# A change to a kernel

A Trainium2 kernel in raw Bass. Each change is traced through the code before it is run; then its result is given, and at the end why.

## The inputs

From the reference program:

~~~python
D_MODEL = 1024
BATCH = 1
SEQ = 512
DEPTH = 2
HEAD_DIM = 64
ROPE_DIM = HEAD_DIM // 4
ROPE_THETA = 500000.0
Q_BLOCK = 128
LN_EPS = 1e-5
DIFF_HEADS = 4
NSA_HEADS = 8
NSA_KV_HEADS = 2
NSA_CMP_LEN = 32
NSA_CMP_STRIDE = 16
NSA_CMP_HIDDEN = 256
NSA_SEL_LEN = 64
NSA_TOPK = 8
NSA_WINDOW = 512
NSA_Q_BLOCK = 64
NSA_N_BRANCH = 3
NSA_BIG = 1e4
NEG = -1e30
FOX_HEADS = D_MODEL // HEAD_DIM
FOX_WIDTH = FOX_HEADS * HEAD_DIM
D_FF = 4 * D_MODEL
ALPHA = (2 * DEPTH) ** 0.25
BETA = (8 * DEPTH) ** -0.25
N_EVEN = (DEPTH + 1) // 2
N_ODD = DEPTH // 2
DIFF_QK = DIFF_HEADS * 2 * HEAD_DIM
DIFF_V = DIFF_HEADS * 2 * HEAD_DIM
NSA_Q = NSA_HEADS * HEAD_DIM
NSA_KV = NSA_KV_HEADS * HEAD_DIM
EVEN_SPLITS = (DIFF_QK, DIFF_QK, DIFF_V, NSA_Q, NSA_KV, NSA_KV, NSA_KV, NSA_KV, NSA_KV, NSA_KV, NSA_HEADS * NSA_N_BRANCH)
EVEN_COLS = sum(EVEN_SPLITS)
EVEN_MIX = DIFF_V + NSA_Q
ODD_SPLITS = (FOX_WIDTH, FOX_WIDTH, FOX_WIDTH, FOX_HEADS)
ODD_COLS = sum(ODD_SPLITS)
DEPTH_2 = 1
def setup_inputs(seed=0):
    out = dict(first_inputs(seed))
    for name, value in second_inputs(seed + 1).items():
        if name != "x":
            out[name + "_2"] = value
    return out
def setup_inputs(seed=0):
    import zlib
    import numpy as np
    out = dict(_drawn_inputs(seed))
    spreads = {}
    factors = {'diff_subln': 23.651,
     'nsa_pe': 30.325,
     'nsa_cmp_b1': 56.516,
     'ctx_2': 8.0,
     'c_ctx_2': 8.0,
     'b_ada_2': 4.245,
     'ssd_conv_b_2': 8.0,
     'ssd_dt_bias_2': 3.251,
     'ssd_d_2': 35.161,
     'ssd_norm_w_2': 4.602,
     'pool_scale_2': 8.0,
     'ln1_b_2': 2.776,
     'ffn_conv_b_2': 8.0,
     'ln2_b_2': 2.852,
     'nsa_cmp_w1': 2.95}
    for name, (base, spread) in spreads.items():
        noise = np.random.default_rng([zlib.crc32(name.encode()), seed]).standard_normal(out[name].shape)
        drawn = base * np.exp(spread * noise) if base else spread * noise
        out[name] = __import__('jax').numpy.asarray(drawn.astype(out[name].dtype))
    for name, factor in factors.items():
        out[name] = (out[name] * factor).astype(out[name].dtype)
    return out
~~~

## The kernel

This version passes the check below. Parts that the changes do not touch are left out, as marked.

~~~python
import math
from contextlib import ExitStack
import numpy as np
import concourse.bass as bass
from concourse import mybir
F32 = mybir.dt.float32
F32R = mybir.dt.float32r
ALU = mybir.AluOpType
ACT = mybir.ActivationFunctionType
AX = mybir.AxisListType
P = 128
D = 1024
S = 512
TT = S // P
KT = D // P
# ... lines 16 to 18 left out
ALPHA = 4.0 ** 0.25
LN_EPS = 1e-5
BIG = 2.0 ** 100
N_CMP = 31
# ... lines 23 to 25 left out
ALPHA_2 = 2.0 ** 0.25
EPS_2 = 1e-6
# ... lines 28 to 30 left out
def shape_constants():
    half = 8
# ... lines 33 to 65 left out
    at, where = 0, {}
# ... lines 67 to 72 left out
    scale = 1.0 / math.sqrt(S * HD)
# ... lines 74 to 79 left out
        heads[h, h * P:(h + 1) * P] = 1
# ... lines 81 to 92 stand in the diff
    where = A["where"]
    st = Stages()
    st.add("x0", tr=8)
    st.add("proj0", quarters=24, act=24)
    st.add("cmp", quarters=8, act=4)
# ... lines 98 to 126 stand in the diff
    SMALL_INPUTS = 5 * 16
# ... lines 128 to 140 left out
    with ctx:
        def sb(name, shape):
            return ctx.enter_context(nc.sbuf_tensor(name + "_sb", shape, F32))
        def pb(name):
            return ctx.enter_context(nc.psum_tensor(name, [P, 512], F32))
        def sem(name):
            return ctx.enter_context(nc.semaphore(name))
        X = sb("X", [P, TT, D])
        with ExitStack() as overlay:
            Hh, Hl, Wh, Wl, XTh, XTl = (overlay.enter_context(nc.sbuf_tensor(name, shape, F32R)) for name, shape in (
# ... lines 151 to 153 left out
        SC = sb("SC", [P, 2, TT, S])
        PT = sb("PT", [P, TT, S])
        qb = sb("qb", [P, 2, S])
        kb = sb("kb", [P, 2, S])
        XT = sb("XT", [P, KT, S])
        ring = sb("ring", [P, 2, 4096])
        raw = ring[:, 1, :].rearrange("p (s q n) -> p s q n", s=2, q=2)
        QT, KTT = wide[:, 0:8, :], wide[:, 8:16, :]
        V = wide[:, 16:24, :].rearrange("p (t h) n -> p t (h n)", t=TT)
        O = wide[:, 24:32, :].rearrange("p (t h) n -> p t (h n)", t=TT)
        table = sb("table", [P, A["table"].shape[1]])
        cols = sb("cols", [P, A["cols"].shape[1]])
# ... lines 166 to 172 stand in the diff
        og = sb("og", [P, TT, P])
        lamrow = og[:, 0:2, :].rearrange("p a (b n) -> p a b n", b=2)
        KS4 = sb("KS4", [P, 4, S])
        KSW = KS4[0:HD, :, :].rearrange("p (a b) n -> p a b n", a=2)
        lam = sb("lam", [P, 8])
        subln = sb("subln", [P, P])
# ... lines 179 to 199 left out
        PC = SC[:, 0, 0:2, :].rearrange("p a b -> p (a b)")[:, 0:8 * TT * N_CMP].rearrange("p (h t n) -> p h t n", h=8, t=TT)
# ... lines 201 to 203 left out
        G = [pb(f"G{i}") for i in range(4)]
        TR = [pb(f"TR{i}") for i in range(2)]
        OB = [pb(f"OB{i}") for i in range(2)]
# ... lines 207 to 212 left out
        BANKS = [G, [TR[0], TR[1], OB[1], OB[0]]]
# ... lines 214 to 217 left out
        quarters = sem("slab_quarters_used")
        act_out = sem("psum_emptied_by_scalar")
        dve_out = sem("psum_emptied_by_vector")
# ... lines 221 to 224 left out
        rope_dve = sem("rope_vector_steps")
# ... lines 226 to 231 stand in the diff
        xt_hi = sem("xt_high_parts")
        hid_hi = sem("hidden_high_parts")
        hid_steps = sem("hidden_float32")
        hidden = sem("hidden_low_parts")
# ... lines 236 to 283 left out
        def high_split(act, stage, n, i=0, first=False):
# ... lines 285 to 289 left out
        def low_split(eng, tt_, stage, n, i=0):
# ... lines 291 to 293 left out
        def n_quarters(stage):
            return sum(a + b for a, b in PARTS[stage])
# ... lines 296 to 305 left out
        ctok = tiles(20, 24).rearrange("p (t n) -> p t n", t=2)
        XW = wide[:, 20:24, :]
        Hn = O
# ... lines 309 to 311 left out
        gbc = KS4[:, :, :].rearrange("p a b -> p (a b)")
# ... lines 313 to 318 left out
        DT, DA = CR[:, 0:768], CR[:, 768:1536]
        PTF = PT[0:16, :, :].rearrange("p a b -> p (a b)")
        CF, RV = PTF[:, 0:768], PTF[:, 768:1536]
# ... lines 322 to 433 left out
        def tensor_second(pe, stage_start, slab_wait, mlp_products, out_products):
            mm_, tr_ = nc.tensor.matmul, nc.tensor.transpose
            def by_feature(stage, src, n_tiles, ready):
                base = st(stage, "tr")
                ready()
                for b in range(KT):
                    if base + b >= 2:
                        pe.wait_ge(tr_out, base + b - 1)
                    for t in range(n_tiles):
                        m = tr_(TR[b % 2][:, t * P:(t + 1) * P], src[:, t, b * P:(b + 1) * P], ident)
                    m.then_inc(tr_ready, 1)
            for q in range(4):
                pe.wait_ge(s_two, V2.of(f"dgb{4 * q + 3}"))
                pe.wait_ge(ln_dve, st("ln_ctx", "ln"))
# ... lines 448 to 455 stand in the diff
            slab_wait(s0)
            for k in range(KT):
                m = mm_(G[2][0:16, 0:CTX], lhsT=slab(s0)[:, k, 0:16], rhs=CT[:, k, :], start=(k == 0), stop=(k == KT - 1))
            P2.do("dtc", m)
            for k in range(KT):
                m = mm_(G[0][0:16, :], lhsT=slab(s0)[:, k, 0:16], rhs=XT[:, k, :], start=(k == 0), stop=(k == KT - 1))
            m.then_inc(quarters, 4)
            for n in range(16):
                if n % 4 == 0:
                    slab_wait(s0 + 1 + n // 4)
# ... lines 466 to 557 left out
            for h in range(8):
# ... lines 559 to 565 left out
                for t in range(TT):
                    T_ = slice(t * P, (t + 1) * P)
# ... lines 568 to 573 left out
            for b in range(4):
# ... lines 575 to 577 left out
                    m = tr_(TR[b % 2][:, t * P:(t + 1) * P], Y[:, t, b * P:(b + 1) * P], ident)
# ... lines 579 to 590 stand in the diff
                for b in range(KT):
                    act.wait_ge(tr_ready, base + b + 1)
                    ac(dst[:, b, :], TR[b % 2][:, 0:n_tiles * P], ACT.Identity, scale=modc[:, scale0 + b:scale0 + b + 1],
                       bias=modc[:, shift0 + b:shift0 + b + 1]).then_inc(tr_out, 1)
# ... lines 595 to 603 stand in the diff
            A2.do("dtc", ac(DT[:, S:S + CTX], G[2][0:16, 0:CTX], ACT.Identity, bias=col("dt_bias", 0, 16)))
            act.wait_ge(quarters, q0 + 4)
            A2.do("dtl", ac(DT[:, 0:S], G[0][0:16, :], ACT.Identity, bias=col("dt_bias", 0, 16)))
# ... lines 607 to 612 left out
            for m in range(9):
                if m < 8:
                    act.wait_ge(quarters, q0 + 4 + m + 1)
# ... lines 616 to 669 left out
            for h in range(8):
# ... lines 671 to 676 left out
                for j in range(TT):
                    if j:
                        m = ac(M[:, j, 0:j * P], G[2 * (h % 2) + 1][:, 0:j * P], ACT.Exp, bias=ncs[:, j, 8 + h:9 + h])
                    if j < 3:
                        m = ac(M[:, j, (j + 1) * P:S], G[2 * (h % 2)][:, (j + 1) * P:S], ACT.Exp, bias=ncs[:, j, h:h + 1])
# ... lines 682 to 685 left out
            A2.do("ss", ac(ys[:, 2, :, :], ys[:, 0, :, :], ACT.Sqrt))
# ... lines 687 to 694 stand in the diff
                if b >= 2:
                    act.wait_ge(tr_out, base + b - 1)
                for dst, sem_ in ((act_buf[b % 2], x_val), (XTh[:, b, :], xt_hi)):
                    ac(dst, TR[b % 2][:, :], ACT.Identity, scale=modc[:, 32 + b:33 + b], bias=modc[:, 24 + b:25 + b]).then_inc(sem_, 1)
            first_splits("ffn2")
            n, u, q, a0, h = 0, 0, st("ffn2", "quarters"), st("ffn2", "act"), st("ffn2", "hidden")
            Q = SPLIT0["ffn2"]
# ... lines 702 to 724 left out
            def high_hidden(i, e):
                act.wait_ge(hid_steps, i * 2 + (h + u // 2 + e + 1))
                ac(hidden_tile(Hh, i, e), SUMS[2 * (e % 2)].unsqueeze(1), ACT.Copy).then_inc(hid_hi, 1)
            act.wait_ge(s_twog, G2.of("padz"))
            for up, down in PARTS["ffn2"]:
# ... lines 730 to 735 left out
                for j in range(down):
# ... lines 737 to 744 stand in the diff
            dve.wait_ge(ada_moved, 16)
            for n, c in enumerate((8, 32, 56)):
# ... lines 747 to 753 left out
            V2.do("bdz", nc.vector.memset(bd[:, :, :], 0.0))
# ... lines 755 to 762 stand in the diff
                    if k == m:
# ... lines 764 to 897 left out
            def gated_residual(x, ps, g, at, alpha=ALPHA_2):
                dve.wait_ge(dve_out, at + (st("out2", "dve") - 1))
                tt(out=ogf, in0=ps, in1=g, op=ALU.mult).then_inc(res_steps, 1)
# ... lines 901 to 912 stand in the diff
                dve.wait_ge(xt_hi, 16 + b + 1)
                tt(out=XTl[:, b, :], in0=act_buf[b % 2], in1=XTh[:, b, :], op=ALU.subtract).then_inc(tr_out, 1)
            a0, q0, h0, u = st("ffn2", "act"), st("ffn2", "quarters"), st("ffn2", "hidden"), 0
# ... lines 916 to 933 left out
            def low_hidden(i, e):
                dve.wait_ge(hid_hi, i * 2 + (h0 + u // 2 + e + 1))
                tt(out=hidden_tile(Hl, i, e), in0=SUMS[2 * (e % 2)].unsqueeze(1), in1=hidden_tile(Hh, i, e), op=ALU.subtract).then_inc(hidden, 1)
            def four_tiles(i, first=False):
                for pair in range(2):
# ... lines 939 to 941 left out
                    taps(i, pair, range(2, 5))
# ... lines 943 to 948 stand in the diff
                with dve.Fori(1, up // 4) as i:
                    four_tiles(i)
# ... lines 951 to 962 stand in the diff
            sp.dma_start(table[:, :], A["table"]).then_inc(s_const, 16)
# ... lines 964 to 966 left out
            def slabs(first, last, q0):
                with sp.Fori(0, (last - first) // 2) as i:
                    for e in range(2):
                        s = first + e
                        sp.wait_ge(quarters, i * 8 + (q0 + 4 * e - 4))
# ... lines 972 to 1039 left out
            sp.wait_ge(ln_dve, st.total["ln"])
            sp.dma_start(out.rearrange("o (t p) d -> p (o t) d", p=P), X[:, :, :]).then_inc(s_out, 16)
            sp.wait_ge(s_out, 16)
        @block.gpsimd
        def _(gp):
# ... lines 1045 to 1047 left out
                         .rearrange("p o (a b d) -> p (o a) b d", a=2, b=2)).then_inc(s_small_in, 16)
            gp.dma_start(subln[:, :], A["diff_subln"].partition_broadcast(P).rearrange("p o d -> p (o d)")).then_inc(s_small_in, 16)
# ... lines 1050 to 1056 stand in the diff
            gp.wait_ge(s_const, CONSTS)
            for r, (g, *_) in enumerate(ROPED0):
# ... lines 1059 to 1065 left out
            for j in range(2):
                for g in range(2):
                    src = KTT[g * HD:(g + 1) * HD, 4 + j, :]
# ... lines 1069 to 1103 left out
        PTS = [XT[:, 0:4, :], XT[:, 4:8, :]]
        TRS = [TR[0], TR[1], G[2], G[3]]
# ... lines 1106 to 1245 left out
        def _(pe):
# ... lines 1247 to 1255 left out
            def transposes(stage, src, ready):
                base = st(stage, "tr")
                for t in range(TT):
                    ready(t)
                    for h in range(2):
                        n = base + 2 * t + h
                        if n >= 2:
                            pe.wait_ge(tr_out, n - 1)
                        for b in range(4):
                            c = (4 * h + b) * P
                            mm = nc.tensor.transpose(TR[h][:, b * P:(b + 1) * P], src[:, t, c:c + P], ident)
                        mm.then_inc(tr_ready, 1)
# ... lines 1268 to 1287 left out
            def mlp_products(stage, tr_stage, ada=None):
                stage_start(stage)
                pe.wait_ge(tr_out, st(tr_stage, "tr") + 8)
                Q, a, v, h = SPLIT0[stage], st(stage, "act"), st(stage, "dve"), st(stage, "hidden")
                per = 2 if stage == "ffn2" else 1
                for part, (up, down) in enumerate(PARTS[stage]):
                    if part:
                        pe.wait_ge(dve_out, v + 4)
                    with pe.Fori(0, up // 4) as i:
                        for m in range(4):
                            pe.wait_ge(w_lo, i * 4 + (Q + m + 1))
# ... lines 1299 to 1302 left out
                        if ada is not None:
                            ada_sums(ada + part, i)
                    Q, a = Q + up, a + up
                    if ada is not None:
# ... lines 1307 to 1313 stand in the diff
                            pe.wait_ge(act_out, a)
                        w = [x[:, (Q + j) % 4, :].rearrange("p (k c) -> p k c", k=2) for x in (Wh, Wl)]
                        for k in range(2):
                            n = 2 * (j // 2) + k
                            pe.wait_ge(hidden, h + n + 1)
                            for t in range(TT):
                                T_ = slice(t * P, (t + 1) * P)
                                for x, (lh, wx) in enumerate(((Hh, w[0]), (Hh, w[1]), (Hl, w[0]))):
# ... lines 1322 to 1327 stand in the diff
            pe.wait_ge(tr_out, 8)
            roped = {g: r for r, (g, *_) in enumerate(ROPED0)}
# ... lines 1330 to 1337 left out
            for g in range(24):
# ... lines 1339 to 1342 left out
                kind, cols_, _ = GROUPS0[g]
                for k in range(KT):
                    w = slab(g // 4)[:, k, cols_[0]:cols_[1]]
                    if kind == "F":
                        mm = nc.tensor.matmul(G[g % 4][:, :], lhsT=w, rhs=XT[:, k, :], start=(k == 0), stop=(k == KT - 1))
# ... lines 1348 to 1388 left out
            for h in range(8):
# ... lines 1390 to 1392 left out
                for t in range(TT):
                    mm = nc.tensor.transpose(TR[h % 2][0:N_CMP, t * P:(t + 1) * P], PC[:, h, t, 0:N_CMP], ident)
# ... lines 1395 to 1398 left out
                for t in range(TT):
                    mm = nc.tensor.matmul(OB[h % 2][:, t * HD:(t + 1) * HD], lhsT=PT[0:N_CMP, h % 2, t * P:(t + 1) * P],
                                          rhs=vcc[:, h // 4, :], start=True, stop=True)
                mm.then_inc(s_smallp, 1)
# ... lines 1403 to 1406 left out
            pe_attend(pe, "nsa", 2, 8, HD, lambda i, j: qb[:, j % 2, :], lambda i, j: KSW[:, j % 2, j // 4, :],
# ... lines 1408 to 1416 stand in the diff
            for g in range(25):
                if g % 4 == 0:
                    slab_wait(s0 + g // 4)
# ... lines 1420 to 1422 left out
                for k in range(KT):
                    if g < 16:
                        mm = nc.tensor.matmul(G[g % 4][:, :], lhsT=sl[:, k, (g % 4) * P:(g % 4 + 1) * P], rhs=XT[:, k, :],
                                              start=(k == 0), stop=(k == KT - 1))
                    elif g < 24:
                        t = g % 4
                        mm = nc.tensor.matmul(G[t][:, :], lhsT=XT[:, k, t * P:(t + 1) * P], rhs=sl[:, k, :],
                                              start=(k == 0), stop=(k == KT - 1))
                    else:
                        mm = nc.tensor.matmul(G[0][0:16, :], lhsT=sl[:, k, 0:16], rhs=XT[:, k, :],
                                              start=(k == 0), stop=(k == KT - 1))
                mm.then_inc(quarters, 4 if g == 24 else 1)
            pe.wait_ge(act_out, a0 + 25)
            pe.wait_ge(tr_out, st("x2", "tr") + 8)
            pe.wait_ge(crow_in, 80)
            pe_attend(pe, "fox", 8, 2, HD + 2, lambda i, j: qb[:, j % 2, :], lambda i, j: kb[:, j % 2, :],
# ... lines 1439 to 1445 stand in the diff
        def _(act):
            def copies(stage):
                base = st(stage, "tr")
                for n in range(8):
                    act.wait_ge(tr_ready, base + n + 1)
# ... lines 1451 to 1459 stand in the diff
            def split_copies(stage):
                base = st(stage, "tr")
                for n in range(8):
                    act.wait_ge(tr_ready, base + n + 1)
# ... lines 1464 to 1514 left out
            nc.scalar.activation(PC[:, :, :, :], PC[:, :, :, :], ACT.Exp, scale=-1.0).then_inc(s_smalla, 1)
# ... lines 1516 to 1523 left out
            act.wait_ge(s_small, SMALL["rms"])
# ... lines 1525 to 1535 stand in the diff
                act.wait_ge(quarters, q0 + (g + 1 if g < 24 else 28))
                if g < 8:
                    o, i_, sc_ = KTT[:, g, :], G[g % 4][:, :], 1.0
                elif g < 16:
# ... lines 1540 to 1542 left out
                else:
                    o, i_ = crow[:, 0, :], G[0][0:16, :]
                    nc.scalar.activation(o, i_, ACT.Identity, bias=cols[0:16, 4:5]).then_inc(act_out, 1)
                    continue
                nc.scalar.activation(o, i_, ACT.Copy, scale=sc_).then_inc(act_out, 1)
            act.wait_ge(s_small, SMALL["fabs"])
            nc.scalar.activation(crow[:, 2, :], crow[:, 1, :], ACT.Exp, scale=-1.0).then_inc(s_smalla, 1)
            act.wait_ge(s_smalla, SMALLA["fexp"])
# ... lines 1551 to 1562 stand in the diff
            def step(ins, wait=True):
                small[0] += 1
                ins.then_inc(s_small, 1)
                if wait:
# ... lines 1567 to 1579 stand in the diff
                        dve.wait_ge(ada_in[(k // 2) % 2], j * 32 + 16 * (8 * part + k // 4 + 1))
# ... lines 1581 to 1585 left out
                    else:
                        dve.wait_ge(ada_steps, j * 8 + (32 * part + k))
                        nc.vector.scalar_tensor_tensor(out=ogf, in0=w, scalar=c, in1=ogf, op0=ALU.mult, op1=ALU.add).then_inc(ada_steps, 1)
            def ada_move(part, j, less=0):
                dve.wait_ge(ada_cols, j + (4 * part + 1 - less))
                at = 48 + 4 * part if isinstance(j, int) and j - less == 3 else j * 4 + (12 * part - 4 * less)
                dst, bias = ((x[:, bass.ds(at + o, 4)] if not isinstance(at, int) else x[:, at + o:at + o + 4]) for x, o in ((modc, 0), (cols2, 16)))
                nc.vector.tensor_tensor(out=dst, in0=OB[0][:, 0:4], in1=bias, op=ALU.add).then_inc(ada_moved, 1)
            def xt_low(stage, done):
                for n in range(8):
                    dve.wait_ge(xt_hi, done + n + 1)
                    t, h = n // 2, n % 2
# ... lines 1598 to 1603 stand in the diff
                def four(part, i):
                    if not (isinstance(i, int) and i == 0):
                        ada_move(part, i, 1)
                    for m in range(4):
# ... lines 1608 to 1612 left out
                        at = bass.ds(i * 4 + m, 1) if not isinstance(i, int) else slice(4 * i + m, 4 * i + m + 1)
# ... lines 1614 to 1618 left out
                for part, (up, down) in enumerate(PARTS[stage]):
                    four(ada + part, 0)
                    with dve.Fori(1, 3) as i:
                        four(ada + part, i)
                    four(ada + part, 3)
                    n, u = n + up, u + up
                    ada_move(ada + part, 3)
                    for j in range(down):
# ... lines 1627 to 1671 stand in the diff
            step(nc.vector.tensor_reduce(lam[:, 0:2], lamrow[:, :, 0, :], AX.X, ALU.add))
            mark("lam")
            step(nc.vector.tensor_scalar(subln[:, :], subln[:, :], 1.0 - LAM_INIT, None, ALU.mult))
            for r, (g, *dst) in enumerate(ROPED0):
                which, idx = dst
# ... lines 1677 to 1790 left out
            mark("mixed0")
# ... lines 1792 to 1794 left out
            step(nc.vector.tensor_scalar(cc, cc, 1.0, None, ALU.add))
# ... lines 1796 to 1806 stand in the diff
            mark("fabs")
# ... lines 1808 to 1810 left out
            step(nc.vector.tensor_tensor(out=crow[:, 0, :], in0=crow[:, 0, :], in1=crow[:, 1, :], op=ALU.subtract))
            step(nc.vector.tensor_tensor_scan(out=crow[:, 1, :], data0=crow[:, 0, :], data1=crow[:, 0, :], initial=0.0,
                                              op0=ALU.add, op1=ALU.bypass))
# ... lines 1814 to 1825 stand in the diff
    out = []
# ... lines 1827 to 1842 left out
def kernel(**inputs):
# ... lines 1844 to 1850 left out
        up, down = up_chunks(a["mlp_w_up"][i]), down_chunks(a["mlp_w_down"][i], ((0, 16), (16, 32)))
# ... lines 1852 to 1867 left out
    down = down_chunks(a["ffn_w_down_2"][0], ((0, 12), (12, 22)))
# ... lines 1869 to 1897 left out
    A = {n: nc.dram_tensor(n, v.shape, F32, kind="ExternalInput").ap() for n, v in arrays.items()}
    A["where"] = where
    A["crow"] = nc.dram_tensor("forget_rows", (16, 2, S), F32, kind="Internal").ap()
# ... lines 1901 to 1904 left out
~~~

## The check

Each version is built for the chip and then run in the instruction-level simulator with its race detector on. The run must end, and the outputs must be finite and agree with the reference within bounds. A version can fail by a data race, a semaphore race, a deadlock, NaN or inf, wrong values, a read of memory that it has not written, or a refusal by the build. The simulator fills memory that was never written with NaN and refuses most reads of bytes that still belong to an earlier tile.

## Change 1, to the kernel above

~~~diff
--- before.py
+++ after.py
@@ -81,12 +81,15 @@
     return table, where, dft_len, dft_ch, heads
 class Stages:
     def __init__(self):
-        self.total, self.base, self.before = {}, {}, {}
+        self.total, self.base, self.before, self.own = {}, {}, {}, {}
     def add(self, stage, **counts):
         self.before[stage] = dict(self.total)
         for what, n in counts.items():
             self.base[stage, what] = self.total.get(what, 0)
+            self.own[stage, what] = n
             self.total[what] = self.total.get(what, 0) + n
+    def total_until(self, stage, what, rest):
+        return self.base[stage, what] + self.own[stage, what] - rest
     def __call__(self, stage, what):
         return self.base[stage, what]
 def build(nc, A, out, debug=None):
@@ -98,29 +101,44 @@
     st.add("diff", units=8, loads=2)
     st.add("nsa", units=16, loads=1)
     st.add("mixed0", tr=8)
-    st.add("out0", quarters=8, dve=8, ln=26, std=1)
+    st.add("out0", quarters=8, dve=8, ln=32, std=4)
     st.add("x1", tr=8)
-    st.add("mlp0", quarters=64, act=32, hidden=32, dve=16, ln=26, std=1)
+    st.add("mlp0", quarters=64, act=32, hidden=32, dve=16, ln=32, std=4)
     st.add("x2", tr=8)
     st.add("proj1", quarters=28, act=25)
     st.add("fox", units=16)
     st.add("mixed1", tr=8)
-    st.add("out1", quarters=8, dve=8, ln=26, std=1)
+    st.add("out1", quarters=8, dve=8, ln=32, std=4)
     st.add("x3", tr=8)
-    st.add("mlp1", quarters=64, act=32, hidden=32, dve=16, ln=26, std=1)
-    st.add("ln_ctx", ln=10, std=1)
+    st.add("mlp1", quarters=64, act=32, hidden=32, dve=16, ln=32, std=4)
+    st.add("ln_ctx", ln=12, std=2)
     st.add("x_ctx", tr=8)
-    st.add("ln_x", ln=18, std=1)
+    st.add("ln_x", ln=24, std=4)
     st.add("x4", tr=8)
     st.add("w_in", quarters=20)
     st.add("dft", quarters=4)
-    st.add("out2", quarters=8, dve=8, ln=26, std=1)
-    st.add("ln_ffn", ln=18, std=1)
+    st.add("out2", quarters=8, dve=8, ln=56, std=8)
     st.add("x5", tr=8)
-    st.add("ffn2", quarters=66, act=44, hidden=22, dve=16, ln=26, std=1)
+    st.add("ffn2", quarters=66, act=44, hidden=22, dve=16, ln=32, std=4)
     SLAB = {}
     for stage, n in (("proj0", 6), ("cmp", 2), ("out0", 2), ("proj1", 7), ("out1", 2), ("w_in", 5), ("dft", 1), ("out2", 2)):
         SLAB[stage] = sum(n_ for _, n_ in SLAB.values()), n
+    PLAIN = ("s0", "s1", "ag", "ve", "rc", "nm")
+    FULL = PLAIN + ("ga", "bi")
+    LN_ORDER = {}
+    for stage in ("out0", "out1"):
+        LN_ORDER[stage] = [(op, t) for t in range(TT) for op in FULL]
+    LN_ORDER["out2"] = [(op, t) for t in range(TT) for op in FULL + tuple(op + "'" for op in PLAIN)]
+    for stage in ("mlp0", "mlp1", "ffn2"):
+        LN_ORDER[stage] = [(op, t) for t in range(TT + 1) for op, t in
+                           ([("nm", t - 1)] if t else []) + ([(op, t) for op in PLAIN[:5]] if t < TT else [])
+                           + ([("ga", t - 1), ("bi", t - 1)] if t else [])]
+    for stage, n in (("ln_ctx", 2), ("ln_x", TT)):
+        LN_ORDER[stage] = [(op, t) for t in range(n) for op in PLAIN[:2]] + [(op, t) for op in PLAIN[2:] for t in range(n)]
+    LN_PLACE = {(stage, *x): st(stage, "ln") + i + 1 for stage, order in LN_ORDER.items() for i, x in enumerate(order)}
+    for stage, order in LN_ORDER.items():
+        assert len(order) == {"out2": 56, "ln_ctx": 12, "ln_x": 24}.get(stage, 32)
+    NORMS = ("out0", "mlp0", "out1", "mlp1", "out2", "ffn2")
     PARTS = {"mlp0": ((16, 16), (16, 16)), "mlp1": ((16, 16), (16, 16)), "ffn2": ((24, 12), (20, 10))}
     SPLIT0 = {"mlp0": 0, "mlp1": 64, "ffn2": 128}
     CONSTS = 2 * 16
@@ -166,7 +184,7 @@
         rows = sb("rows", [P, 2, D])
         stat = sb("stat", [P, TT, 2, 6])
         agg = sb("agg", [P, TT, 2])
-        rstd = sb("rstd", [P, 3, TT])
+        rstd = sb("rstd", [P, 4, TT])
         mn = sb("mn", [P, 2, TT])
         sm = sb("sm", [P, 2, TT])
         rs = sb("rs", [P, 2, TT])
@@ -226,6 +244,8 @@
         gb_in = sem("gain_bias_in")
         ln_dve = sem("layer_norm_vector_steps")
         ln_std = sem("layer_norm_deviations")
+        ln_norm = sem("layer_norm_normalized")
+        down_done = sem("down_tiles_in_psum")
         raw_in = [sem("raw_even_in"), sem("raw_odd_in")]
         w_hi = sem("weight_high_parts")
         w_lo = sem("weight_low_parts")
@@ -448,8 +468,8 @@
                 for n in range(4):
                     m = mm_(G[q][:, n * P:(n + 1) * P], lhsT=ones[:, :], rhs=DGB(4 * q + n), start=True, stop=True)
                 P2.do(f"gb{q}", m)
-            by_feature("x_ctx", ctok, 2, lambda: pe.wait_ge(ln_dve, st("ln_ctx", "ln") + 10))
-            by_feature("x4", Hn, TT, lambda: pe.wait_ge(ln_dve, st("ln_x", "ln") + 18))
+            by_feature("x_ctx", ctok, 2, lambda: pe.wait_ge(ln_norm, st("ln_ctx", "std") + 2))
+            by_feature("x4", Hn, TT, lambda: pe.wait_ge(ln_norm, st("ln_x", "std") + 4))
             s0 = SLAB["w_in"][0]
             pe.wait_ge(tr_out, st("x4", "tr") + 8)
             pe.wait_ge(s_twoa, A2.of("gb3"))
@@ -579,12 +599,12 @@
                 P2.do(f"ym{b}", m)
             pe.wait_ge(s_twoa, A2.of("ym3"))
             out_products("out2", "x4")
-            by_feature("x5", Hn, TT, lambda: pe.wait_ge(ln_dve, st("ln_ffn", "ln") + 18))
+            by_feature("x5", Hn, TT, lambda: pe.wait_ge(ln_norm, st("out2", "std") + 8))
             mlp_products("ffn2", "x5")
         def hidden_tile(x, i, e):
             at = 2 * i + e if isinstance(i, int) else i * 2 + e if e >= 0 else (i - 1) * 2 + (e + 2)
             return x[:, at:at + 1, :] if isinstance(at, int) else x[:, bass.ds(at, 1), :]
-        def scalar_second(act, first_splits, deviation):
+        def scalar_second(act, first_splits, normalize):
             ac = nc.scalar.activation
             def modulated(stage, dst, n_tiles, scale0, shift0):
                 base = st(stage, "tr")
@@ -595,9 +615,9 @@
             for q in range(4):
                 act.wait_ge(s_twop, P2.of(f"gb{q}"))
                 A2.do(f"gb{q}", ac(gbc[:, q * 512:(q + 1) * 512], G[q][:, :], ACT.Copy))
-            deviation("ln_ctx", 8)
+            normalize("ln_ctx", ctok, ctok)
             modulated("x_ctx", CT, 2, 56, 48)
-            deviation("ln_x")
+            normalize("ln_x", X, Hn)
             modulated("x4", XT, TT, 8, 0)
             q0 = st("w_in", "quarters")
             act.wait_ge(s_twop, P2.of("dtc"))
@@ -687,8 +707,7 @@
             for b in range(4):
                 act.wait_ge(s_twop, P2.of(f"ym{b}"))
                 A2.do(f"ym{b}", ac(XT[:, b, :], TR[b % 2][:, :], ACT.Copy, scale=col("norm", b)))
-            deviation("out2")
-            deviation("ln_ffn")
+            normalize("out2", then=Hn)
             base, v = st("x5", "tr"), 0
             for b in range(KT):
                 act.wait_ge(tr_ready, base + b + 1)
@@ -737,8 +756,8 @@
                     if n + j + 3 < n_quarters("ffn2"):
                         high_split(act, "ffn2", n + j + 3)
                 n += down
-            deviation("ffn2")
-        def vector_second(dve, residual, layer_norm):
+            normalize("ffn2")
+        def vector_second(dve, down_wait, layer_norm):
             tt, ts, stt = nc.vector.tensor_tensor, nc.vector.tensor_scalar, nc.vector.scalar_tensor_tensor
             def own(name):
                 dve.wait_ge(s_two, V2.of(name))
@@ -755,8 +774,8 @@
             V2.do("pwz", nc.vector.memset(poolw[:, :, :], 0.0))
             dve.wait_ge(s_ctx, 16)
             own("mod3")
-            layer_norm("ln_ctx", EPS_2, n_tiles=2, src=ctok, dst=ctok)
-            layer_norm("ln_x", EPS_2, src=X, dst=Hn)
+            layer_norm("ln_ctx", EPS_2, src=ctok)
+            layer_norm("ln_x", EPS_2)
             own("halfw")
             for m in range(9):
                 for k, w in CONV:
@@ -901,12 +920,13 @@
                 dve.wait_ge(res_steps, at)
                 stt(out=x, in0=x, scalar=alpha, in1=ogf, op0=ALU.mult, op1=ALU.add).then_inc(dve_out, 1)
             q0 = st("out2", "quarters")
-            for n in range(8):
-                h, t = n // 4, n % 4
+            def mixed(h, t):
+                n = 4 * h + t
                 dve.wait_ge(quarters, q0 + n + 1)
                 gated_residual(X[:, t, h * 512:(h + 1) * 512], G[t][:, :], gbc[:, h * 512:(h + 1) * 512], n + 1)
-            layer_norm("out2", EPS_2)
-            layer_norm("ln_ffn", EPS_2, src=X, dst=Hn, again=True)
+            for t in range(TT):
+                mixed(0, t)
+            layer_norm("out2", EPS_2, residual_of=lambda t: mixed(1, t), eps_then=EPS_2)
             base = st("x5", "tr")
             for b in range(KT):
                 dve.wait_ge(x_val, b + 1)
@@ -943,6 +963,9 @@
                     if not (first and pair == 0):
                         low_hidden(i, pair - 1)
                     taps(i, pair, range(5, 8))
+            def fed(half, t, alpha, at):
+                c = slice(half * 512, (half + 1) * 512)
+                gated_residual(X[:, t, c], BANKS[half][t][:, :], gbc[:, 1024 + half * 512:1536 + half * 512], at, alpha)
             q = q0
             for part, (up, down) in enumerate(PARTS["ffn2"]):
                 four_tiles(0, True)
@@ -951,12 +974,16 @@
                 product(up // 4, -1)
                 low_hidden(up // 4, -1)
                 q, u = q + up + down, u + up
+                if part == 0:
+                    for half in range(2):
+                        dve.wait_ge(quarters, q - 1 + half)
+                        for t in range(TT):
+                            fed(half, t, ALPHA_2, 8 + 4 * half + t + 1)
+            def last_tile(t):
+                down_wait("ffn2", t)
                 for half in range(2):
-                    dve.wait_ge(quarters, q - 1 + half)
-                    for t in range(TT):
-                        gated_residual(X[:, t, half * 512:(half + 1) * 512], BANKS[half][t][:, :], gbc[:, 1024 + half * 512:1536 + half * 512],
-                                       8 + 8 * part + 4 * half + t + 1, 1.0 if part else ALPHA_2)
-            layer_norm("ffn2", EPS_2)
+                    fed(half, t, 1.0, 16 + 2 * t + half + 1)
+            layer_norm("ffn2", EPS_2, residual_of=last_tile)
         @block.sync
         def _(sp):
             sp.dma_start(X[:, :, :], A["x"].rearrange("o (t p) d -> p (o t) d", p=P)).then_inc(s_x, 16)
@@ -1050,7 +1077,7 @@
             gp.dma_start(cols2[:, :], A["cols2"]).then_inc(s_small_in, 16)
             def gain_bias(n, gain, bias):
                 if n:
-                    gp.wait_ge(ln_dve, 26 * n if n < 5 else st("ln_ffn", "ln"))
+                    gp.wait_ge(ln_dve, LN_PLACE[NORMS[n - 1], "bi", TT - 1])
                 gp.dma_start(rows[:, 0, :], gain.partition_broadcast(P)).then_inc(gb_in, 16)
                 gp.dma_start(rows[:, 1, :], bias.partition_broadcast(P)).then_inc(gb_in, 16)
             gain_bias(0, A["ln_gain"][0, 0, :], A["ln_bias"][0, 0, :])
@@ -1307,7 +1334,7 @@
                         pe.wait_ge(ada_moved, 4 * (ada + part) + 4)
                     if part:
                         pe.wait_ge(dve_out, v + 8)
-                    for j in range(down):
+                    for j in range(down - 2 * part):
                         half = 1 - j % 2 if j < down - 2 else j % 2
                         pe.wait_ge(w_lo, Q + j + 1)
                         if j == 1:
@@ -1322,6 +1349,19 @@
                                     mm = nc.tensor.matmul(BANKS[half][t][:, :], lhsT=lh[:, n, T_], rhs=wx[:, k, :],
                                                           start=(n == 0 and x == 0), stop=(n == down - 1 and x == 2))
                         mm.then_inc(quarters, 1)
+                    if part:
+                        pe.wait_ge(w_lo, Q + down)
+                        pe.wait_ge(hidden, h + down)
+                        for t in range(TT):
+                            T_ = slice(t * P, (t + 1) * P)
+                            for half in range(2):
+                                w = [x[:, (Q + down - 2 + half) % 4, :].rearrange("p (k c) -> p k c", k=2) for x in (Wh, Wl)]
+                                for k in range(2):
+                                    n = down - 2 + k
+                                    for x, (lh, wx) in enumerate(((Hh, w[0]), (Hh, w[1]), (Hl, w[0]))):
+                                        mm = nc.tensor.matmul(BANKS[half][t][:, :], lhsT=lh[:, n, T_], rhs=wx[:, k, :],
+                                                              start=False, stop=(k == 1 and x == 2))
+                            mm.then_inc(down_done if t < TT - 1 else quarters, 1 if t < TT - 1 else 2)
                     Q, h = Q + down, h + up // per
             pe.wait_ge(s_const, CONSTS)
             transposes("x0", X, lambda t: pe.wait_ge(s_x, 16))
@@ -1408,9 +1448,9 @@
                       lambda i, j, b: V[:, b, 512 + (j % 2) * P + (j // 4) * HD:512 + (j % 2) * P + (j // 4) * HD + HD], HD, 1)
             transposes("mixed0", O, lambda t: pe.wait_ge(s_small, SMALL["rms"] + 2 * (t + 1)))
             out_products("out0", "mixed0")
-            transposes("x1", X, lambda t: pe.wait_ge(ln_dve, 14 + 3 * (t + 1)))
+            transposes("x1", X, lambda t: pe.wait_ge(ln_dve, LN_PLACE["out0", "bi", t]))
             mlp_products("mlp0", "x1", ada=0)
-            transposes("x2", X, lambda t: pe.wait_ge(ln_dve, 26 + 14 + 3 * (t + 1)))
+            transposes("x2", X, lambda t: pe.wait_ge(ln_dve, LN_PLACE["mlp0", "bi", t]))
             stage_start("proj1")
             pe.wait_ge(tr_out, st("x2", "tr") + 8)
             s0, a0 = SLAB["proj1"][0], st("proj1", "act")
@@ -1439,7 +1479,7 @@
                       lambda i, j, b: V[:, b, bass.ds(i * P + j * HD, HD)] if not isinstance(i, int) else V[:, b, i * P + j * HD:i * P + (j + 1) * HD], HD, 4)
             transposes("mixed1", O, lambda t: pe.wait_ge(o_used, st("fox", "units") + 16))
             out_products("out1", "mixed1")
-            transposes("x3", X, lambda t: pe.wait_ge(ln_dve, 52 + 14 + 3 * (t + 1)))
+            transposes("x3", X, lambda t: pe.wait_ge(ln_dve, LN_PLACE["out1", "bi", t]))
             mlp_products("mlp1", "x3", ada=2)
             tensor_second(pe, stage_start, slab_wait, mlp_products, out_products)
         @block.scalar
@@ -1451,9 +1491,27 @@
                     t, h = n // 2, n % 2
                     nc.scalar.activation(XT[:, 4 * h:4 * h + 4, t * P:(t + 1) * P], TR[h][:, :].rearrange("p (b c) -> p b c", b=4),
                                          ACT.Copy).then_inc(tr_out, 1)
-            def deviation(stage, steps=14):
-                act.wait_ge(ln_dve, st(stage, "ln") + steps)
-                nc.scalar.activation(rstd[:, 2, :], rstd[:, 1, :], ACT.Sqrt).then_inc(ln_std, 1)
+            def normalize(stage, src=X, dst=X, then=None):
+                n = max(t for _, t in LN_ORDER[stage]) + 1
+                def root(t, mark=""):
+                    act.wait_ge(ln_dve, LN_PLACE[stage, "rc" + mark, t])
+                    nc.scalar.activation(rstd[:, 2, t:t + 1], rstd[:, 1, t:t + 1], ACT.Sqrt).then_inc(ln_std, 1)
+                def apply(t, dst, mark=""):
+                    act.wait_ge(ln_dve, LN_PLACE[stage, "nm" + mark, t])
+                    nc.scalar.activation(dst[:, t, :], src[:, t, :], ACT.Identity, scale=rstd[:, 2, t:t + 1],
+                                         bias=rstd[:, 3, t:t + 1]).then_inc(ln_norm, 1)
+                if stage in ("ln_ctx", "ln_x"):
+                    for t in range(n):
+                        root(t)
+                    for t in range(n):
+                        apply(t, dst)
+                else:
+                    for t in range(n):
+                        root(t)
+                        apply(t, dst)
+                        if then is not None:
+                            root(t, "'")
+                            apply(t, then, "'")
             def first_splits(stage):
                 for n in range(3):
                     high_split(act, stage, n, first=True)
@@ -1525,11 +1583,11 @@
             nc.scalar.activation(rmsq[:, 1, :], rmsq[:, 0, :], ACT.Sqrt).then_inc(s_smalla, 1)
             nc.scalar.activation(csil[:, 0, :, :].rearrange("p a k -> p (a k)"), cols2[:, 0:16], ACT.Exp, scale=-1.0).then_inc(s_smalla, 1)
             copies("mixed0")
-            deviation("out0")
+            normalize("out0")
             split_copies("x1")
             first_splits("mlp0")
             relu("mlp0")
-            deviation("mlp0")
+            normalize("mlp0")
             copies("x2")
             a0, q0 = st("proj1", "act"), st("proj1", "quarters")
             for g in range(25):
@@ -1551,12 +1609,12 @@
             nc.scalar.activation(crow[:, 1, :], crow[:, 2, :], ACT.Ln, bias=1.0).then_inc(s_smalla, 1)
             act_attend(act, "fox", 8, 2)
             copies("mixed1")
-            deviation("out1")
+            normalize("out1")
             split_copies("x3")
             first_splits("mlp1")
             relu("mlp1")
-            deviation("mlp1")
-            scalar_second(act, first_splits, deviation)
+            normalize("mlp1")
+            scalar_second(act, first_splits, normalize)
         @block.vector
         def _(dve):
             small = [0]
@@ -1567,13 +1625,14 @@
                     dve.wait_ge(s_small, small[0])
             def mark(name, add=0):
                 assert SMALL[name] == small[0] + add, (name, SMALL[name], small[0] + add)
-            def residual(stage, alpha):
-                q0 = st(stage, "quarters")
-                for h in range(2):
-                    for t in range(TT):
-                        dve.wait_ge(quarters, q0 + 4 * h + t + 1)
-                        nc.vector.scalar_tensor_tensor(out=X[:, t, h * 512:(h + 1) * 512], in0=X[:, t, h * 512:(h + 1) * 512], scalar=alpha,
-                                                       in1=G[t][:, :], op0=ALU.mult, op1=ALU.add).then_inc(dve_out, 1)
+            def residual(stage, alpha, h, t):
+                dve.wait_ge(quarters, st(stage, "quarters") + 4 * h + t + 1)
+                nc.vector.scalar_tensor_tensor(out=X[:, t, h * 512:(h + 1) * 512], in0=X[:, t, h * 512:(h + 1) * 512], scalar=alpha,
+                                               in1=G[t][:, :], op0=ALU.mult, op1=ALU.add).then_inc(dve_out, 1)
+            def out_norm(stage):
+                for t in range(TT):
+                    residual(stage, ALPHA, 0, t)
+                layer_norm(stage, LN_EPS, residual_of=lambda t: residual(stage, ALPHA, 1, t))
             def ada_steps_of(part, j, ks):
                 for k in ks:
                     if k % 2 == 0:
@@ -1598,6 +1657,11 @@
                     x = [y[:, 4 * h:4 * h + 4, t * P:(t + 1) * P] for y in (XTl, XTh)]
                     nc.vector.tensor_tensor(out=x[0], in0=TR[h][:, :].rearrange("p (b c) -> p b c", b=4), in1=x[1],
                                             op=ALU.subtract).then_inc(tr_out, 1)
+            def down_wait(stage, t):
+                if t < TT - 1:
+                    dve.wait_ge(down_done, 3 * ("mlp0", "mlp1", "ffn2").index(stage) + t + 1)
+                else:
+                    dve.wait_ge(quarters, st(stage, "quarters") + n_quarters(stage))
             def mlp(stage, alpha, ada):
                 n, u = 0, 0
                 q, h = st(stage, "quarters"), st(stage, "hidden")
@@ -1627,45 +1691,63 @@
                         if n + j + 3 < n_quarters(stage):
                             low_split(dve, nc.vector.tensor_tensor, stage, n + j + 3)
                     n += down
+                    def add(half, t, scale):
+                        nc.vector.scalar_tensor_tensor(out=X[:, t, half * 512:(half + 1) * 512], in0=X[:, t, half * 512:(half + 1) * 512],
+                                                       scalar=scale, in1=BANKS[half][t][:, :],
+                                                       op0=ALU.mult, op1=ALU.add).then_inc(dve_out, 1)
+                    if part == 0:
+                        for half in range(2):
+                            dve.wait_ge(quarters, q + n - 1 + half)
+                            for t in range(TT):
+                                add(half, t, alpha)
+                def last_tile(t):
+                    down_wait(stage, t)
+                    dve.wait_ge(dve_out, st(stage, "dve") + 8)
                     for half in range(2):
-                        dve.wait_ge(quarters, q + n - 1 + half)
-                        for t in range(TT):
-                            if part:
-                                dve.wait_ge(dve_out, st(stage, "dve") + 4 * half + t + 1)
-                            nc.vector.scalar_tensor_tensor(out=X[:, t, half * 512:(half + 1) * 512], in0=X[:, t, half * 512:(half + 1) * 512],
-                                                           scalar=1.0 if part else alpha, in1=BANKS[half][t][:, :],
-                                                           op0=ALU.mult, op1=ALU.add).then_inc(dve_out, 1)
+                        add(half, t, 1.0)
+                layer_norm(stage, LN_EPS, residual_of=last_tile)
             norms = [0]
-            def layer_norm(stage, eps, n_tiles=TT, src=X, dst=None, again=False):
-                b = st(stage, "ln")
-                for t in range(n_tiles):
-                    if (stage, "dve") in st.base:
-                        dve.wait_ge(dve_out, st(stage, "dve") + (4 if stage[:3] == "out" else 12) + t + 1)
-                    elif again and t == 0:
-                        dve.wait_ge(ln_dve, b)
-                    for h in range(2):
-                        nc.vector.bn_stats(stat[:, t, h, :], src[:, t, h * 512:(h + 1) * 512]).then_inc(ln_dve, 1)
-                for t in range(n_tiles):
-                    dve.wait_ge(ln_dve, b + 2 * t + 2)
-                    nc.vector.bn_aggr(agg[:, t, :], stat[:, t, :, :]).then_inc(ln_dve, 1)
-                b += 3 * n_tiles
-                dve.wait_ge(ln_dve, b)
-                nc.vector.tensor_scalar(rstd[:, 0, :], agg[:, :, 1], eps, None, ALU.add).then_inc(ln_dve, 1)
-                dve.wait_ge(ln_dve, b + 1)
-                nc.vector.reciprocal(rstd[:, 1, :], rstd[:, 0, :]).then_inc(ln_dve, 1)
-                b += 2
-                dve.wait_ge(ln_std, st(stage, "std") + 1)
-                if dst is None:
-                    norms[0] += 1
-                    dve.wait_ge(gb_in, 32 * norms[0])
-                for t in range(n_tiles):
-                    nc.vector.tensor_scalar((src if dst is None else dst)[:, t, :], src[:, t, :], agg[:, t, 0:1], rstd[:, 2, t:t + 1],
-                                            ALU.subtract, ALU.mult).then_inc(ln_dve, 1)
-                    if dst is None:
-                        dve.wait_ge(ln_dve, b + 3 * t + 1)
-                        nc.vector.tensor_tensor(out=X[:, t, :], in0=X[:, t, :], in1=rows[:, 0, :], op=ALU.mult).then_inc(ln_dve, 1)
-                        dve.wait_ge(ln_dve, b + 3 * t + 2)
-                        nc.vector.tensor_tensor(out=X[:, t, :], in0=X[:, t, :], in1=rows[:, 1, :], op=ALU.add).then_inc(ln_dve, 1)
+            def layer_norm(stage, eps, src=X, residual_of=None, eps_then=None):
+                def own(op, t):
+                    dve.wait_ge(ln_dve, LN_PLACE[stage, op, t])
+                applied, roots = st(stage, "std"), 0
+                double = stage == "out2"
+                for op, t in LN_ORDER[stage]:
+                    mark = op[2:]
+                    r = rstd[:, :, t:t + 1]
+                    nth = 1 + (2 * t + (mark == "'") if double else t)
+                    op = op[:2]
+                    if op in ("s0", "s1"):
+                        h = int(op[1])
+                        if h == 0 and not mark and residual_of is not None:
+                            residual_of(t)
+                            dve.wait_ge(dve_out, st.total_until(stage, "dve", TT - 1 - t))
+                        if h == 0 and mark:
+                            own("bi", t)
+                        ins = nc.vector.bn_stats(stat[:, t, h, :], src[:, t, h * 512:(h + 1) * 512])
+                    elif op == "ag":
+                        own("s1" + mark, t)
+                        ins = nc.vector.bn_aggr(agg[:, t, :], stat[:, t, :, :])
+                    elif op == "ve":
+                        own("ag" + mark, t)
+                        ins = nc.vector.tensor_scalar(r[:, 0, :], agg[:, t, 1:2], eps if not mark else eps_then, None, ALU.add)
+                    elif op == "rc":
+                        own("ve" + mark, t)
+                        ins = nc.vector.reciprocal(r[:, 1, :], r[:, 0, :])
+                    elif op == "nm":
+                        dve.wait_ge(ln_std, applied + nth)
+                        ins = nc.vector.scalar_tensor_tensor(out=r[:, 3, :], in0=agg[:, t, 0:1], scalar=-1.0, in1=r[:, 2, :],
+                                                             op0=ALU.mult, op1=ALU.mult)
+                    elif op == "ga":
+                        if t == 0:
+                            norms[0] += 1
+                            dve.wait_ge(gb_in, 32 * norms[0])
+                        dve.wait_ge(ln_norm, applied + nth)
+                        ins = nc.vector.tensor_tensor(out=X[:, t, :], in0=X[:, t, :], in1=rows[:, 0, :], op=ALU.mult)
+                    else:
+                        own("ga", t)
+                        ins = nc.vector.tensor_tensor(out=X[:, t, :], in0=X[:, t, :], in1=rows[:, 1, :], op=ALU.add)
+                    ins.then_inc(ln_dve, 1)
             dve.wait_ge(s_const, CONSTS)
             dve.wait_ge(s_small_in, SMALL_INPUTS)
             step(nc.vector.tensor_tensor(out=lamrow[:, :, 0, :], in0=lamrow[:, :, 0, :], in1=lamrow[:, :, 1, :], op=ALU.mult))
@@ -1796,11 +1878,9 @@
             step(nc.vector.reciprocal(cc, cc))
             step(nc.vector.tensor_tensor(out=cs_, in0=cc, in1=cols2[:, 0:16], op=ALU.mult))
             step(nc.vector.memset(ones[:, :], 1.0))
-            residual("out0", ALPHA)
-            layer_norm("out0", LN_EPS)
+            out_norm("out0")
             xt_low("x1", 0)
             mlp("mlp0", ALPHA, ada=0)
-            layer_norm("mlp0", LN_EPS)
             dve.wait_ge(act_out, st("proj1", "act") + 25)
             step(nc.vector.tensor_scalar(crow[:, 2, :], crow[:, 0, :], -1.0, None, ALU.mult))
             step(nc.vector.tensor_tensor(out=crow[:, 1, :], in0=crow[:, 0, :], in1=crow[:, 2, :], op=ALU.max))
@@ -1814,12 +1894,10 @@
             step(nc.vector.tensor_scalar(crow[:, 2, :], crow[:, 1, :], -1.0, None, ALU.mult))
             mark("fox")
             dve_attend(dve, "fox", 8, 2, HD, fin_fox)
-            residual("out1", ALPHA)
-            layer_norm("out1", LN_EPS)
+            out_norm("out1")
             xt_low("x3", 8)
             mlp("mlp1", ALPHA, ada=2)
-            layer_norm("mlp1", LN_EPS)
-            vector_second(dve, residual, layer_norm)
+            vector_second(dve, down_wait, layer_norm)
 def slab_layout(w, width=512):
     K, n = w.shape
     w = np.pad(w, ((0, 0), (0, -n % width)))
~~~

### Trace

1. The diff, in order.
 - `Stages`: adds `own` and `total_until`. The `ln` and `std` counts change, and `ln_ffn` merges into `out2`.
 - `LN_ORDER`/`LN_PLACE`: names each `ln_dve` place.
 - `rstd` grows to 4 rows. New semaphores are `ln_norm` and `down_done`.
 - `tensor_second`: the x_ctx, x4 and x5 transposes wait on `ln_norm`.
 - `scalar_second` and `scalar`: `deviation` becomes `normalize` (root, then apply on X, ctok or Hn).
 - `vector_second`: the out2 residuals split into `mixed`, and the ffn2 ones into `fed` and `last_tile`.
 - gpsimd: `gain_bias` waits on the `bi` place of the last tile.
 - PE `mlp_products`: in part 1 the last two down quarters run tile by tile, with `down_done`.
 - The x1, x2 and x3 waits go through `LN_PLACE`.
 - DVE: `residual` works per (h,t). `out_norm`, `down_wait`, `mlp` and `layer_norm` are rewritten.

2. Order counts. `out0` is 4×8 = 32. `out2` is 4×(8+6) = 56. For mlp0 the trips of t are 5, then 1+5+2 = 8 three times, then 1+2 = 3, giving 5+24+3 = 32. `ln_ctx` is 4+8 = 12 and `ln_x` is 8+16 = 24. In the mlp comprehension the inner `for op, t in (...)` builds its list with the outer t before rebinding, so mlp0 starts s0..rc of tile 0, nm0, s0..rc of tile 1, ga0, bi0. The assertions hold.

3. Does out0 get its waits right? `out_norm` issues `residual(stage, ALPHA, 0, t)` four times, so `dve_out` reaches base+4. `layer_norm` then calls `residual_of(0)`, reaching base+5, and waits for `total_until("out0","dve",3)` = base+8−3 = base+5. Tile 1 has base+6 against base+8−2 = base+6, and tile 3 has base+8 against base+8. Each wait equals what has been issued, so the tile's X is complete before `bn_stats`.

4. The ACT side in out0. `root(0)` waits for `rc` place 5, writes `rstd[:, 2, 0:1]` and raises `ln_std` to 1. DVE `nm` waits for `applied + nth` = 0+1, writes row 3 and makes `ln_dve` 6. `apply(0)` waits for 6 and so has both columns, its own square root included, because `nm` started only after `ln_std`. `ga` waits for `ln_norm` ≥ 1, and `bi` waits for `ga`. The scale and bias operands are [P,1] SBUF columns, which the ScalarE page allows. The x1 transposes of tile t wait for `bi` of t. Out0 closes.

5. `gain_bias(1)` waits for `LN_PLACE["out0","bi",3]` = 32, after the last read of `rows`. `norms[0]` rises only at `ga` of tile 0, so `gb_in` is asked for 32, then 64. These agree.

6. PE tail in mlp0, part 1. `range(down - 2 * part)` gives j = 0..13. The tail takes slots (Q+14+half)%4, with n = 14 and 15. The old loop for j = 14 and 15 had half = j%2, that is 0 and 1, with the same n, so the products match. It waits for `w_lo` Q+16 and `hidden` h+16. Tiles 0 to 2 add 1 each to `down_done`, and tile 3 adds 2 to `quarters`, which restores 16 for the part. `start=False` continues groups opened by n = 0, and each bank gets its stop at k = 1, x = 2. DVE reads the two banks of tile t only after that tile's signal, while PE is in the banks of later tiles.

7. Does DVE's own counting in mlp0 fit the interleaving? In part 0, `for half in range(2)` over four tiles runs `add(half, t, alpha)` eight times: `dve_out` = base+8. Part 1 runs no add inside the loop. Then `layer_norm(stage, LN_EPS, residual_of=last_tile)` begins with (s0, 0). `last_tile(0)` waits for `down_done` ≥ 1 and for `dve_out` ≥ base+8, both of which are reached. It then issues `add(0,0,1.0)` and `add(1,0,1.0)`: base+10.

8. The next line is `dve.wait_ge(dve_out, st.total_until(stage, "dve", TT - 1 - t))`. For mlp0 `own` is 16, and t = 0 gives rest 3, so the target is base+16−3 = base+13. Only base+10 has been issued. For t = 1 the target would be base+14 against base+12, for t = 2 base+15 against base+14, and for t = 3 base+16 against base+16. The expression takes off one increment per remaining tile, whereas a remaining mlp tile carries two.

9. Could another increment lift 10 to 13? In the printed lines `dve_out` is raised by `residual`, by `add` and by the ffn2 gated update, all on DVE. The stage declares `dve=16`, which is exactly 8 in part 0 plus 8 in the four last tiles. Additions 11 to 16 come from `last_tile(1)` onwards, which stand behind this wait in DVE's own stream. The next stage with `dve` increments, out1, is later still on DVE. The base is exact too: out0 contributed 8, so the wait asks for 21 while the semaphore stops at 18.

10. What follows? `bn_stats` of tile 0 never issues, so `ln_dve` stays at 32. ACT's `root(0)` for mlp0 waits for place 32+5 = 37. PE finishes the tail and stops in the x2 transposes at the `bi` place. SP ends waiting for `ln_dve`. Nothing releases DVE, whatever the timing.

11. Remaining places. The ffn2 `fed` numbers are consistent: part 0 uses 9..16, part 1 uses 16+2t+half+1, and each waits one lower from the out2 base. After tile 0 the same `total_until` line again asks for base+13 with base+10 reached. For out2 the per-tile count is one, so it fits. `ln_x` writes Hn only from ACT, and x4 waits for all four applies. None of these is reached before mlp0.

12. Weighing: out0 runs as counted, with no race found in its handover. The first certain fault is DVE in mlp0, waiting for three `dve_out` increments that only its own later instructions supply. It occurs on every schedule. The forecast is a hang at the layer norm of the first MLP.

Verdict before the run: it deadlocks (chance of passing: 3 in 100).

### Result

The version deadlocked.

~~~text
DeadlockException: Deadlock detected!
simulate(): machine quiescent with 23 timeline(s) still parked — deadlock:
  core 0 I-11080: parked on SemWait { wait: SyncWait { sync_type: semaphore, id: 107, ant_name: Some("psum_emptied_by_vector"), wait_mode: sem_ge_imm, wait_value: Some(21), wait_reg: None }, receive_overhead_ns: 7 }
  core 0 I-222: parked on SemWait { wait: SyncWait { sync_type: semaphore, id: 105, ant_name: Some("slab_quarters_used"), wait_mode: sem_ge_reg, wait_value: None, wait_reg: Some("SP_tmp_219") }, receive_overhead_ns: 0 }
  core 0 I-3729: parked on SemWait { wait: SyncWait { sync_type: semaphore, id: 114, ant_name: Some("layer_norm_vector_steps"), wait_mode: sem_ge_imm, wait_value: Some(45), wait_reg: None }, receive_overhead_ns: 12 }
  core 0 I-623: parked on SemWait { wait: SyncWait { sync_type: semaphore, id: 140, ant_name: Some("vector_small_steps"), wait_mode: sem_ge_imm, wait_value: Some(71), wait_reg: None }, receive_overhead_ns: 8 }
  core 0 I-8151: parked on SemWait { wait: SyncWait { sync_type: semaphore, id: 114, ant_name: Some("layer_norm_vector_steps"), wait_mode: sem_ge_imm, wait_value: Some(37), wait_reg: None }, receive_overhead_ns: 8 }
[cut]
~~~

## Trying a fix

Step 8 found this fault: I-11080's wait for 21 on `psum_emptied_by_vector` is step 9's target, while only 18 increments precede it. `total_until` must subtract two increments per remaining tile in `mlp0`, `mlp1` and `ffn2`, but one in the `out` stages; this one call serves all six.

~~~diff
--- before.py
+++ after.py
@@ -1722,5 +1722,5 @@
                         if h == 0 and not mark and residual_of is not None:
                             residual_of(t)
-                            dve.wait_ge(dve_out, st.total_until(stage, "dve", TT - 1 - t))
+                            dve.wait_ge(dve_out, st.total_until(stage, "dve", (TT - 1 - t) * (1 if stage[:3] == "out" else 2)))
                         if h == 0 and mark:
                             own("bi", t)
~~~

The targets in the MLP stages become base+10, 12, 14 and 16, exactly what has been issued per tile; the `out` targets stay as they were. No count or space changes. Code after the first MLP tile now runs for the first time: reuse of `TR` banks by the x2 transposes, the double norm of `out2`, and `ffn2`. The printed handovers there count out, so a pass is likely, with some risk in left-out lines. Chance of passing: 84 in 100.

The patched version passed the check.

The run confirms that the changed target ends the deadlock and that the later norms, `ffn2` included, pass the check in the simulator; the patched version was not run on a chip. The patch cures the fault: each wait equals the increments issued so far and still covers both halves before `bn_stats`. It adds no order beyond that, keeps the tile-by-tile overlap, and the one call needs no second mend.

## Why change 1 failed

A wait can be met only by increments issued ahead of it in its own stream, or by increments of another engine that do not themselves depend on an instruction behind the wait. Before the change, all sixteen additions of an MLP stage stood ahead of `layer_norm`, so its `dve_out` waits could always be met. A chip would hang too (not run): the Trainium skill's "Debugging Trainium Hangs" lists unsatisfiable semaphore waits as a cause of hangs.

The trace in hindsight. The forecast of the trace was right, by the true cause. Step 8 decided it, and step 9 turned its target into 21, the value in the message; the 18 is a count from the code. Step 10 is false in "SP ends waiting for `ln_dve`": the register named `SP_tmp_219` shows SP parked on `slab_quarters_used`, with a target held in a register as in its printed slab loop, and so before its final wait. Its place for `root(0)` is confirmed, and so is its stop of PE at the `bi` place of tile 0. The wait for `vector_small_steps` was not forecast. The patched version leaves the split down products of step 6 and the handover of steps 3 and 4 as they were, which bears those steps out in the simulator. Step 9 leaned on `dve=16` as well as on printed increments, parts of the kernel being left out. Its list of what raises `dve_out` omits the gated updates of `out2`, which are also on DVE and behind the wait.

To carry over. When one shared wait target is computed from remaining tiles, count how many increments each tile adds in every stage that uses it, and check that each tile's target can be reached without an increment that stands behind the wait on the same engine.
